# A change to a kernel

A Trainium2 kernel in raw Bass. Each change is traced through the code before it is run; then its result is given, and at the end why.

## The inputs

From the reference program:

~~~python
D_MODEL = 1024
BATCH = 1
SEQ = 512
DEPTH = 1
D_BRANCH = 512
N_BRANCHES = 3
EPS = 1e-6
GMLP_CHUNK = 128
GMLP_GROUPS = 4
GMLP_GDIM = D_BRANCH // GMLP_GROUPS
GLA_HEADS = 4
GLA_DK = D_BRANCH // 2 // GLA_HEADS
GLA_DV = D_BRANCH // GLA_HEADS
GLA_GATE_RANK = 16
GLA_GATE_TAU = 16.0
GLA_CHUNK = 64
DSA_HEADS = 4
DSA_HDIM = D_BRANCH // DSA_HEADS
DSA_IDX_HEADS = 4
DSA_IDX_DIM = 64
DSA_QBLOCK = 128
DSA_TOPK_MAX = 256
N_BUCKETS = 32
MAX_DISTANCE = 128
N_GROUPS = 4
EXPERTS_PER_GROUP = 4
N_EXPERTS = N_GROUPS * EXPERTS_PER_GROUP
D_EXPERT = 256
TOPK_IN_GROUP = 2
IN_SIZES = (
    D_BRANCH, D_BRANCH,
    GLA_HEADS * GLA_DK, GLA_HEADS * GLA_DK,
    GLA_HEADS * GLA_DV, GLA_HEADS * GLA_DV,
    GLA_GATE_RANK,
    DSA_HEADS * DSA_HDIM, DSA_HEADS * DSA_HDIM, DSA_HEADS * DSA_HDIM,
    DSA_IDX_HEADS * DSA_IDX_DIM, DSA_IDX_DIM, DSA_IDX_HEADS,
    N_BRANCHES * D_MODEL,
)
N_IN = sum(IN_SIZES)
N_META = 16
BLOCK_Q = 128
META_PAD = BLOCK_Q - N_META
def setup_inputs(seed=0):
    out = dict(first_inputs(seed))
    for name, value in second_inputs(seed + 1).items():
        if name != "x":
            out[name + "_2"] = value
    return out
def setup_inputs(seed=0):
    import zlib
    import numpy as np
    out = dict(_drawn_inputs(seed))
    spreads = {}
    factors = {'gmlp_ln_g': 4.503,
     'gmlp_ln_b': 22.964,
     'gmlp_b_s': 2.959,
     'gla_b_gate': 6.052,
     'gla_norm_g': 3.163,
     'dsa_qnorm_g': 8.0,
     'dsa_knorm_g': 8.0,
     'b_branch_gate': 4.775,
     'b_group': 51.369,
     'b_router': 44.499,
     'b_forget_2': 4.888,
     'g_ffn2_post_2': 3.684,
     'rel_bias': 4.629}
    for name, (base, spread) in spreads.items():
        noise = np.random.default_rng([zlib.crc32(name.encode()), seed]).standard_normal(out[name].shape)
        drawn = base * np.exp(spread * noise) if base else spread * noise
        out[name] = __import__('jax').numpy.asarray(drawn.astype(out[name].dtype))
    for name, factor in factors.items():
        out[name] = (out[name] * factor).astype(out[name].dtype)
    return out
~~~

## The kernel

This version passes the check below. Parts that the changes do not touch are left out, as marked.

~~~python
from contextlib import ExitStack
import numpy as np
import concourse.bass as bass
from concourse import mybir
F32 = mybir.dt.float32
F32R = mybir.dt.float32r
ALU = mybir.AluOpType
ACT = mybir.ActivationFunctionType
AX = mybir.AxisListType.X
P = 128
D = 1024
KT = D // P
SEQ = 512
# ... lines 14 to 19 left out
RING = 3
CH = 2048
SLOTS = 4
TOPK = 128
# ... lines 24 to 29 left out
D_FF = 2816
FF_UNITS = D_FF // 256
# ... lines 32 to 45 left out
class PsumWalk:
    def __init__(self, eng, ready, free):
        self.eng, self.ready, self.free = eng, ready, free
        self.g = 0
        self.more = 0
    def claim(self):
        if self.g >= SLOTS:
            self.eng.wait_ge(self.free[self.g % SLOTS], self.g // SLOTS + self.more)
# ... lines 54 to 57 left out
    def arrive(self):
        self.eng.wait_ge(self.ready[self.g % SLOTS], self.g // SLOTS + 1 + self.more)
# ... lines 60 to 63 left out
    def skip(self, n=1):
        self.g += n
    def wait_released(self, g):
        self.eng.wait_ge(self.free[g % SLOTS], g // SLOTS + 1 + self.more)
    def wait_made(self, g):
        self.eng.wait_ge(self.ready[g % SLOTS], g // SLOTS + 1 + self.more)
class Link:
    def __init__(self, eng, sem):
        self.eng, self.sem, self.n, self.more = eng, sem, 0, 0
# ... lines 73 to 76 left out
    def wait(self, n=None):
        self.eng.wait_ge(self.sem, (self.n if n is None else n) + self.more)
# ... lines 79 to 83 left out
def build(nc, a, one_hot, out):
    with ExitStack() as ctx:
# ... lines 86 to 93 left out
        B = BASE
        w_raw = at("w_raw", B, [RING, CH]); B += RING * CH * 4
        w_hi = at("w_hi", B, [RING, CH], F32R); B += RING * CH * 4
        w_lo = at("w_lo", B, [RING, CH], F32R); B += RING * CH * 4
# ... lines 98 to 170 left out
        bias_rev = ar("bias_rev", 8192, [4, SEQ])
# ... lines 172 to 217 left out
        dist_dram = nc.dram_tensor("dist_dram", (4, 640), F32, kind="Internal").ap()
        ready = [sem(f"psum_ready{s}") for s in range(SLOTS)]
        free = [sem(f"psum_free{s}") for s in range(SLOTS)]
        w_in_sem = [sem(f"chunk_landed{s}") for s in range(RING)]
        hi_done = sem("chunk_hi_done")
        split = sem("chunk_split")
        begun = sem("chunk_begun")
# ... lines 225 to 228 left out
        dist_out = sem("dist_out")
        bias_in = sem("bias_in")
# ... lines 231 to 269 left out
        gmlp_done = sem("gmlp_done")
# ... lines 271 to 282 left out
        n_ff, n_p2, n_m2 = 3 * FF_UNITS, 12, 12
        P2 = [("fm", CC2), ("fm", CC2 + 256), ("fm", CI2), ("fm", CI2 + 256), ("fm", CB2), ("fm", CB2 + 256),
              ("fm", K2), ("fm", K2 + 256), ("fm", Q2), ("fm", Q2 + 256), ("tm", V2), ("tm", V2 + 256)]
        NCHUNK = n_p1 + n_m1 + n_wo + n_moe + n_ff + n_p2 + n_m2 + n_wo + n_ff
        block = ctx.enter_context(nc.Block())
        @block.sync
        def _(sp):
            count = [0, 0]
            def load(src, shape_k, n, more=0):
                c = count[0]
                if c >= RING:
                    sp.wait_ge(split, c - RING + 1 + more)
                dst = w_raw[:, c % RING, :].rearrange("p (k n) -> p k n", k=shape_k)
                sp.dma_start(dst, src).then_inc(w_in_sem[c % RING], 16)
                count[0] += 1
            def cols(name, c0):
                load(wk(name)[:, :, c0:c0 + 256], KT, 256)
            def load_mod(n):
                if n >= 2:
                    sp.wait_ge(mod_used, n - 1)
                sp.dma_start(mod_raw[:, n % 2, :, :], wk("w_mod")[:, :, 256 * n:256 * n + 256]).then_inc(mod_in[n % 2], 16)
            def row(name, r, n, tile, src=None):
                s = src if src is not None else a[name].rearrange("a (r n) -> (a r) n", n=P)
                sp.dma_start(tile[r:r + n, :], s).then_inc(vec_in, 16)
            sp.dma_start(x_tok[:, :, :], a["x"][0].rearrange("(t p) d -> p t d", p=P)).then_inc(x_in, 16)
# ... lines 308 to 319 left out
            sp.dma_start(oh_sb[0:32, :], one_hot).then_inc(oh_in, 16)
            sp.dma_start(relb[0:32, :], a["rel_bias"]).then_inc(oh_in, 16)
            sp.dma_start(meta_sb[0:META, :], a["meta_tokens_2"]).then_inc(oh_in, 16)
            w1 = wk("w_in")
            sp.dma_start(w_small[:, :, 0:16], w1[:, :, G_A:G_A + 16]).then_inc(small_in, 16)
            sp.dma_start(w_small[:, :, 16:80], w1[:, :, D_IK:D_IK + 64]).then_inc(small_in, 16)
            sp.dma_start(w_small[:, :, 80:144], w1[:, :, D_IK:D_IK + 64]).then_inc(small_in, 16)
            sp.dma_start(w_small[:, :, 144:148], w1[:, :, D_IW:D_IW + 4]).then_inc(small_in, 16)
            sp.dma_start(w_gate2[0:16, :], a["gla_w_gate2"][0]).then_inc(small_in, 16)
            sp.dma_start(w_route[:, :, 0:4], wk("w_group")).then_inc(small_in, 16)
            sp.dma_start(w_route[:, :, 4:20], wk("w_router")).then_inc(small_in, 16)
            sp.dma_start(b_route[:, 0:4], a["b_group"][0:1, :].to_broadcast([P, 4])).then_inc(small_in, 16)
            sp.dma_start(b_route[:, 4:20], a["b_router"][0:1, :].to_broadcast([P, 16])).then_inc(small_in, 16)
            sp.dma_start(w_forget[:, :, :], wk("w_in_2")[:, :, F2:F2 + 8]).then_inc(small_in, 16)
            sp.dma_start(b_fox[0:8, 0:1], a["b_forget_2"].rearrange("a h -> h a")).then_inc(small_in, 16)
            for s in range(SLOTS):
                sp.wait_ge(ready[s], 2)
            for n in range(MOD1):
                load_mod(n)
            for c in range(RING):
                cols("w_in", P1[c][1])
            sp.wait_ge(dist_ready, 1)
            sp.dma_start(dist_dram, dist_sb[0:4, :]).then_inc(dist_out, 16)
            sp.wait_ge(ready[SMALL_TILE % SLOTS], SMALL_TILE // SLOTS + 1)
            m = MOD1
            for n, k in enumerate(MODS_AT):
                for _ in range(k):
                    load_mod(m)
                    m += 1
                if RING + n < n_p1:
                    cols("w_in", P1[RING + n][1])
            sp.wait_ge(mod_used, MODN)
            sp.dma_start(ws[:, :, :], a["gmlp_w_s"][0].rearrange("g t s -> t g s")).then_inc(gm_in, 16)
            sp.dma_start(ln_rows[:, 0, :], a["gmlp_ln_g"][0:1, :].to_broadcast([P, DB])).then_inc(gm_in, 16)
            sp.dma_start(ln_rows[:, 1, :], a["gmlp_ln_b"][0:1, :].to_broadcast([P, DB])).then_inc(gm_in, 16)
            sp.dma_start(bs_rows[:, :, :], a["gmlp_b_s"].rearrange("a g t -> a (g t)").to_broadcast([P, 4 * P])
                         .rearrange("p (g t) -> p g t", g=4)).then_inc(gm_in, 16)
            def merge_loads(w_gate, gate0, w_up, n_br):
                for mq in range(2):
                    c0 = count[0]
                    with sp.Fori(0, n_br) as n:
                        count[0] = c0
                        for j in range(2):
                            base = gate0 + 512 * mq + 256 * j
# ... lines 364 to 375 stand in the diff
                cols("w_out", 256 * j)
            def swiglu_loads(gate, up, down, units):
                load(gate(0), KT, 256)
                load(up(0), KT, 256)
                c0 = count[0]
                with sp.Fori(0, units - 1) as i:
                    count[0] = c0
                    load(gate(i + 1), KT, 256, i * 3)
                    load(up(i + 1), KT, 256, i * 3)
                    load(down(i), 2, D, i * 3)
                count[0] = c0 + 3 * (units - 1)
                load(down(units - 1), 2, D)
            swiglu_loads(lambda e: a["w_exp_gate"][0].rearrange("e (k p) f -> p e k f", p=P)[:, bass.ds(e, 1)].rearrange("p e k f -> p (e k) f"),
                         lambda e: a["w_exp_up"][0].rearrange("e (k p) f -> p e k f", p=P)[:, bass.ds(e, 1)].rearrange("p e k f -> p (e k) f"),
                         lambda e: a["w_exp_down"][0].rearrange("e (k p) f -> p e k f", p=P)[:, bass.ds(e, 1)].rearrange("p e k f -> p (e k) f"),
                         N_EXP)
            def ffn_loads(w_i, w_o):
                swiglu_loads(lambda e: wk(w_i)[:, :, bass.ds(e * 256, 256)],
                             lambda e: wk(w_i)[:, :, bass.ds(e * 256 + D_FF, 256)],
                             lambda e: wk(w_o)[:, bass.ds(e * 2, 2), :], FF_UNITS)
            ffn_loads("w_ffn1_in_2", "w_ffn1_out_2")
            for _, c0 in P2:
                cols("w_in_2", c0)
            for mq in range(2):
                for n in range(2):
                    for j in range(2):
                        cols("w_in_2", GA2 + D * n + 512 * mq + 256 * j)
                    load(wk(("w_attn_branch_2", "w_conv_branch_2")[n])[:, :, 512 * mq:512 * mq + 512], BT, 512)
            for j in range(4):
                cols("w_out_2", 256 * j)
            ffn_loads("w_ffn2_in_2", "w_ffn2_out_2")
            assert count[0] == NCHUNK
            for t in range(NTOK):
                sp.wait_ge(o_ready, 2 * (t + 1))
                sp.dma_start(out[0, P * t:P * t + P, :], o_tok[:, t, :]).then_inc(out_done, 16)
            sp.wait_ge(out_done, 16 * NTOK)
        @block.gpsimd
        def _(pool):
            pool.memset(ident[:, :], 0.0).then_inc(consts, 1)
            pool.memset(ones[:, :], 1.0).then_inc(consts, 1)
            pool.memset(outside[:, :], 0.0).then_inc(consts, 1)
            pool.memset(eps[:, 0:1], EPS).then_inc(consts, 1)
            pool.memset(eps[:, 1:2], 1.0).then_inc(consts, 1)
            pool.wait_ge(consts, 5)
            pool.affine_select(out=ident[:, :], in_=ident[:, :], compare_op=ALU.not_equal, fill=1.0, base=0,
                               pattern=[[-1, P]], channel_multiplier=1).then_inc(consts, 1)
            pool.affine_select(out=tri[:, :], in_=ones[:, :], compare_op=ALU.is_ge, fill=0.0, base=0,
                               pattern=[[1, P]], channel_multiplier=-1).then_inc(consts, 1)
# ... lines 424 to 434 stand in the diff
                split_chunk(c, c)
            rounds = (NCHUNK - RING) // RING
            with pool.Fori(0, rounds) as i:
                for s in range(RING):
                    split_chunk(RING + s, s, i)
            for c in range(RING * (rounds + 1), NCHUNK):
                split_chunk(c, c % RING)
        @block.tensor
        def _(pe):
            W = PsumWalk(pe, ready, free)
            mm = nc.tensor.matmul
            cur = {"c": 0, "more": 0}
            def begin_chunk():
                c = cur["c"]
                pe.wait_ge(split, c + 1 + cur["more"])
                cur["c"] += 1
                cur["fresh"] = True
                return c % RING
            def product(o, l, r, **k):
                ins = mm(o, l, r, **k)
                if cur["fresh"]:
                    ins.then_inc(begun, 1)
                    cur["fresh"] = False
                return ins
            def three(outs, lhs, rhs, first, last):
                for n, (l, r) in enumerate(((0, 0), (0, 1), (1, 0))):
                    for o, cs in outs:
                        ins = product(o, lhs[l], rhs[r][:, cs], start=first and n == 0, stop=last and n == 2)
                return ins
            def outs_of(s, T):
                return [(PS[:, s, b, 0:n], slice(c0, c0 + n)) for b, (c0, n) in enumerate(halves(T))]
            def fm_chunk(nk, mt, rh, rl_, T):
                s_w = begin_chunk()
                hi = w_hi[:, s_w, :].rearrange("p (k n) -> p k n", k=nk)
                lo = w_lo[:, s_w, :].rearrange("p (k n) -> p k n", k=nk)
                for m in range(mt):
                    s = W.claim()
                    for k in range(nk):
                        cs = slice(P * m, P * m + P)
                        ins = three(outs_of(s, T), (hi[:, k, cs], lo[:, k, cs]), (rh(k), rl_(k)), k == 0, k == nk - 1)
# ... lines 475 to 477 left out
            def tm_chunk(tiles):
                s_w = begin_chunk()
                hi = w_hi[:, s_w, :].rearrange("p (k n) -> p k n", k=KT)
                lo = w_lo[:, s_w, :].rearrange("p (k n) -> p k n", k=KT)
                for t_0, tn in tiles:
                    s = W.claim()
                    for k in range(KT):
                        for n, (l, r) in enumerate(((HH, hi), (HH, lo), (HL, hi))):
# ... lines 486 to 489 left out
            def norm(T):
                s = W.claim()
                for k in range(KT):
                    hcount["sq"] += 1
                    pe.wait_ge(sq_ready, hcount["sq"])
                    for b, (c0, n) in enumerate(halves(T)):
                        ins = mm(PS[:, s, b, 0:n], ones[:, :], Hf[:, k, c0:c0 + n], start=k == 0, stop=k == KT - 1)
# ... lines 497 to 533 left out
            for c0, n in ((0, 16), (16, 128)):
                s = W.claim()
                for k in range(KT):
                    ins = mm(PS[0:n, s, 0, :], w_small[:, k, c0:c0 + n], Hf[:, k, 0:SEQ], start=k == 0, stop=k == KT - 1)
# ... lines 538 to 546 left out
            for n, (kind, _) in enumerate(P1):
# ... lines 548 to 560 left out
                for _ in range(MODS_AT[n]):
# ... lines 562 to 574 left out
            def head_norms(n):
                for _ in range(n):
# ... lines 577 to 581 left out
            def attention(combos, logits, keys, pr, pT, values, o):
                for n in range(len(combos) + 1):
# ... lines 584 to 586 left out
                    if n >= 1:
# ... lines 588 to 592 left out
                        for c0, kt, kn in keys(i):
                            bank, col = (0, P * kt) if kt < 4 else (1, 0)
                            ins = nc.tensor.transpose(PS[0:kn, s, bank, col:col + P], pr[:, par, c0:c0 + kn], ident[:, :])
# ... lines 596 to 599 left out
                        for j, (c0, kt, kn) in enumerate(ks):
# ... lines 601 to 655 left out
            def merge(n_br, yh, yl, t0_):
                rh_, rl_ = h_operands(t0_, SEQ)
                for mq in range(2):
                    c0, g0 = cur["c"], W.g
                    def body(n, n_static):
                        for _ in range(2):
                            fm_chunk(KT, 2, rh_, rl_, SEQ)
                        if n_static is not None:
                            if mq == 0 and n_static == 0:
                                ycount["yl"] += BT * n_br
                                pe.wait_ge(yl_ready, ycount["yl"])
                        fm_chunk(BT, 4, lambda k: yk(yh, n, k), lambda k: yk(yl, n, k), SEQ)
                    def yk(y, n, k):
                        if isinstance(n, int):
                            return y[:, BT * n + k, :]
                        return y[:, bass.ds(n * BT + k, 1), :].rearrange("p a n -> p (a n)")
                    body(0, 0)
                    with pe.Fori(0, n_br - 1) as i:
                        cur["c"], W.g = c0 + 3, g0 + 8
                        cur["more"], W.more = i * 3, i * 2
                        body(i + 1, None)
                    cur["c"], W.g = c0 + 3 * n_br, g0 + 8 * n_br
                    cur["more"], W.more = 0, 0
            merge(3, YH, YL, 0)
            def out_projection():
                await_h()
                rh_, rl_ = h_operands(0, SEQ)
                for _ in range(4):
# ... lines 684 to 703 left out
            def swiglu(units, T, t0_):
                rh_, rl_ = h_operands(t0_, T)
                base = units_done["n"]
                def up():
                    fm_chunk(KT, 2, rh_, rl_, T)
                    fm_chunk(KT, 2, rh_, rl_, T)
                def down(n, par, more=0):
                    pe.wait_ge(moe_act, base + n + 1 + more)
                    fm_chunk(2, KT, lambda k: ah[:, par, k, 0:T], lambda k: al[:, par, k, 0:T], T)
                up()
                c0, g0 = cur["c"], W.g
                pairs = (units - 1) // 2
                with pe.Fori(0, pairs) as i:
                    cur["c"], W.g = c0, g0
                    cur["more"], W.more = i * 6, i * 6
                    for par in range(2):
                        up()
                        down(par, par, i * 2)
                cur["c"], W.g = c0 + 6 * pairs, g0 + 24 * pairs
                cur["more"], W.more = 0, 0
                for n in range(2 * pairs, units):
                    if n + 1 < units:
                        up()
                    down(n, n % 2)
                units_done["n"] += units
            swiglu(N_EXP, SEQ, 0)
            norm(TALL)
            await_h()
            swiglu(FF_UNITS, TALL, 0)
# ... lines 733 to 736 left out
            for k in range(KT):
                for b, (c0, n) in enumerate(halves(TALL)):
                    ins = mm(PS[0:8, s, b, 0:n], w_forget[:, k, :], Hf[:, k, c0:c0 + n], start=k == 0, stop=k == KT - 1)
# ... lines 740 to 742 left out
            for kind, c0 in P2:
                if kind == "tm":
                    tm_chunk(tok5)
                elif c0 in (CB2, CB2 + 256, Q2, Q2 + 256):
# ... lines 747 to 749 left out
            def fox_logits(s, i, h):
                b = 64 * (h % 2)
                n_all = META + P * (i + 1)
                for bank, c0, n in ((0, 0, min(512, n_all)), (1, 512, n_all - 512)):
                    if n > 0:
                        mm(PS[:, s, bank, 0:n], q2[b:b + 64, h // 2, P * i:P * i + P], k2[b:b + 64, h // 2, c0:c0 + n],
                           start=True, stop=False)
                        ins = mm(PS[:, s, bank, 0:n], ident[b:b + 8, b + h:b + h + 1].to_broadcast([8, P]), negF[b:b + 8, c0:c0 + n],
# ... lines 758 to 766 left out
            attention(combos2, fox_logits, lambda i: [(0, 4, META)] + [(META + P * j, j, P) for j in range(i + 1)],
                      pr2, pT2, lambda kt, kn, h: v2[0:kn, kt, 64 * h:64 * h + 64],
                      lambda s, h: PS[64 * (h % 2):64 * (h % 2) + 64, s, 0, 0:P])
            merge(2, YH2, YL2, META)
            out_projection()
            norm(SEQ)
            norm(SEQ)
            await_h()
            swiglu(FF_UNITS, SEQ, 0)
            norm(SEQ)
            pe.wait_ge(r_done, 1)
            for t in range(NTOK):
                for half in range(2):
                    s = W.claim()
                    for k in range(4):
                        ins = nc.tensor.transpose(PS[:, s, 0, P * k:P * k + P],
                                                  R[:, 4 * half + k, META + P * t:META + P * t + P], ident[:, :])
                    W.made(ins)
            assert cur["c"] == NCHUNK
        @block.scalar
        def _(act):
            W = PsumWalk(act, ready, free)
            L = Link(act, act_link)
            af = nc.scalar.activation
            n_ = {"hraw": 0, "hh": 0, "hn": 0, "lg": 0, "ysrc": 0, "merged": 0, "std": 0}
            def ps(s, T=SEQ):
                return PS[:, s, 0, 0:T] if T <= 512 else PS[:, s, 0:2, 0:T // 2]
            def sv(ap, T):
                return ap if T <= 512 else ap.rearrange("p (b n) -> p b n", b=2)
            def evac(out_, func=ACT.Copy, src=None, **k):
                s = W.arrive()
                W.release(af(out_, ps(s) if src is None else src(s), func, **k))
            def norm(T, shift=None, split=True):
                s = W.arrive()
                W.release(af(sv(rs[:, 0:T], T), ps(s, T), ACT.Sqrt, scale=1.0 / D, bias=eps[:, 0:1]))
                if not split:
                    return
                for k in range(KT):
                    n_["hraw"] += 1
                    act.wait_ge(hraw_ready, n_["hraw"])
# ... lines 807 to 812 stand in the diff
                W.release(ins)
            W.skip(2)
            s = W.arrive()
            W.release(af(R[:, :, 0:META], PS[:, s, 0, 0:KT * META].rearrange("p (k t) -> p k t", t=META), ACT.Copy))
            W.skip(1)
            act.wait_ge(cols_ready, 1)
# ... lines 819 to 824 stand in the diff
            def tm(dst, c0, func=ACT.Copy):
                for t in range(NTOK):
                    evac(dst[:, t, c0:c0 + 256], func, src=lambda s: PS[:, s, 0, 0:256])
            def fm(dst, m0, func=ACT.Copy):
                for m in range(2):
                    evac(dst[:, m0 + m, :], func)
            plan = {D_IQ: lambda: fm(iq, 0), A_V: lambda: tm(v, 0, ACT.Gelu_apprx_tanh),
                    A_V + 256: lambda: tm(v, 256, ACT.Gelu_apprx_tanh), A_U: lambda: fm(u, 0, ACT.Gelu_apprx_tanh),
                    A_U + 256: lambda: fm(u, 2, ACT.Gelu_apprx_tanh), G_V: lambda: tm(gv, 0), G_V + 256: lambda: tm(gv, 256),
                    G_Q: lambda: fm(gq, 0), G_K: lambda: fm(gk, 0), G_R: lambda: fm(gr, 0, ACT.Silu),
# ... lines 835 to 840 stand in the diff
                if n == 0:
                    for x in range(12):
                        if x >= 2:
                            act.wait_ge(relu_used, x - 1)
                        s = W.arrive()
                        w = (x // 4 + 2) * P
                        W.release(af(relu_s[:, x % 2, 0:w], PS[:, s, 0, 0:w], ACT.Relu))
                W.skip(MODS_AT[n])
            evac(wsT[:, :, :], src=lambda s: PS[:, s, 0, :].rearrange("p (g t) -> p g t", g=4))
            act.wait_ge(var_ready, 1)
            af(rstd[:, :], mv[:, :, 1], ACT.Sqrt, bias=eps[:, 0:1]).then_inc(std_ready, 1)
            W.skip(4)
            def head_norms(count):
                for _ in range(count):
                    n = n_["hn"]
                    if n >= 2:
                        act.wait_ge(hn_done, n - 1)
                    s = W.arrive()
                    W.release(af(rsh[:, n % 2, :], ps(s), ACT.Sqrt, scale=1.0 / P, bias=eps[:, 0:1]))
                    n_["hn"] += 1
            def attention(combos, width, lg, pr, scale, pT, keys, dst, o):
                for n in range(len(combos) + 1):
                    if n < len(combos):
                        i, h = combos[n]
                        W.skip(1)
                        n_["lg"] += 1
                        act.wait_ge(lg_ready, n_["lg"])
                        w = width(i)
                        c = n % 32
                        af(pr[:, n % 2, 0:w], lg[:, n % 2, 0:w], ACT.Exp, bias=nmax[:, c:c + 1], scale=scale,
                           accum_out=den[:, c:c + 1]).then_inc(p_ready, 1)
                    if n >= 1:
                        i, h = combos[n - 1]
                        s = W.arrive()
                        par = (n - 1) % 2
                        nb = i + 1
                        if keys:
                            L.mark(af(pT[0:META, par, 4, :], PS[0:META, s, 1, 0:P], ACT.Copy))
# ... lines 879 to 884 stand in the diff
                      lambda i, h: dq[:, h, P * i:P * i + P], lambda s, h: PS[:, s, 0, 0:P])
            for j in range(2):
                s = W.arrive()
                W.release(af(Bc[:, j, :], ps(s), ACT.Identity, bias=C1[:, V1["gla_b_gate"] + j:V1["gla_b_gate"] + j + 1]))
                W.wait_released(W.g - 1)
                tt = (t0, t1)[j]
                L(af(tt[:, :], Bc[:, j, :], ACT.Abs))
                L(af(tt[:, :], tt[:, :], ACT.Exp, scale=-1.0))
                af(tt[:, :], tt[:, :], ACT.Ln, bias=eps[:, 1:2]).then_inc(gla_act, 1)
            seq = 0
            for j in range(2):
                for _ in range(7):
                    seq += 1
                    act.wait_ge(exp_arg, seq)
                    b = (t0, t1, t2)[(seq - 1) % 3]
                    if (seq - 1) % 7 >= 3:
                        q = (seq - 1) % 7 - 3
                        bb = b[:, :].rearrange("p (c t) -> p c t", c=8)[:, :, SUB * q:CHUNK]
                    else:
                        bb = b[:, :]
                    af(bb, bb, ACT.Exp, scale=1.0 / 16).then_inc(gla_act, 1)
                W.skip(2)
                s = W.arrive()
                W.release(af(kkT[:, j, :, :], PS[:, s, 0, :].rearrange("p (t d) -> p t d", t=NTOK), ACT.Copy))
            act.wait_ge(exp_arg, seq + 1)
            af(ebl[:, :, :], ebl[:, :, :], ACT.Exp, scale=1.0 / 16).then_inc(gla_act, 1)
            W.skip(7)
            for h in range(4):
                evac(og[:, h, :].rearrange("p (c b t) -> p b c t", b=2, t=CHUNK),
                     src=lambda s: PS[:, s, :, 0:SEQ // 2].rearrange("p b (c t) -> p b c t", t=CHUNK))
            head_norms(4)
            def merge(srcs, yh, sg_, n_br, bias):
                n_["ysrc"] += 1
                act.wait_ge(y_src, n_["ysrc"])
                for n, y in enumerate(srcs):
                    af(yh[:, n, :], y, ACT.Copy).then_inc(yh_ready, 1)
                for mq in range(2):
# ... lines 922 to 933 stand in the diff
                    with act.Fori(0, n_br - 1) as i:
# ... lines 935 to 942 stand in the diff
                act.wait_ge(merged_ready, n_["merged"])
                for k in range(KT):
                    af(HH[:, k, 0:SEQ], Hf[:, k, 0:SEQ], ACT.Copy).then_inc(hh_ready, 1)
            n_["yl"] = 12
            bcol = V1["b_branch_gate"]
            def gate_bias(n, m):
                if isinstance(n, int):
                    return C1[:, bcol + KT * n + m:bcol + KT * n + m + 1]
                return C1[:, bass.ds(n * KT + bcol + m, 1)]
# ... lines 952 to 957 stand in the diff
            act.wait_ge(ex_ready, 1)
            L.mark(af(rt[:, 0, :, :], rt[:, 0, :, :], ACT.Exp))
            af(rt[:, 15, :, 0:1], rt[:, 15, :, 0:1], ACT.Exp).then_inc(ex_done, 1)
# ... lines 961 to 989 stand in the diff
            swiglu(FF_UNITS, TALL)
            norm(TALL, split=False)
            norm(TALL)
            s = W.arrive()
            W.release(af(fz[0:8, 0, :].rearrange("p (b n) -> p b n", b=2), PS[0:8, s, 0:2, 0:TALL // 2], ACT.Identity,
                         bias=b_fox[0:8, 0:1]))
            W.wait_released(W.g - 1)
            L(af(fz[0:8, 1, :], fz[0:8, 0, :], ACT.Abs))
# ... lines 998 to 1012 stand in the diff
            act.wait_ge(negF_ready, 1)
            act.dma_start(negF[64:72, :], negF[0:8, :]).then_inc(negF_twice, 16)
            combos2 = [(i, h) for i in range(NTOK) for h in range(8)]
            attention(combos2, lambda i: META + P * (i + 1), lg2, pr2, 0.125, pT2, True,
                      lambda i, h: ya2[64 * (h % 2):64 * (h % 2) + 64, h // 2, P * i:P * i + P],
                      lambda s, h: PS[64 * (h % 2):64 * (h % 2) + 64, s, 0, 0:P])
# ... lines 1019 to 1028 stand in the diff
                    s = W.arrive()
                    ins = af(o_tok[:, t, 512 * half:512 * half + 512], ps(s), ACT.Copy)
                    W.release(ins)
                    W.wait_released(W.g - 1)
                    act.sem_inc(o_ready, 1)
        @block.vector
        def _(dve):
            W = PsumWalk(dve, ready, free)
            L = Link(dve, dve_link)
            v_ = nc.vector
            tt, ts, stt = v_.tensor_tensor, v_.tensor_scalar, v_.scalar_tensor_tensor
            n_ = {"hh": 0, "mod": 0, "hn": 0, "p": 0, "y": 0}
            def ps(s, T=SEQ):
                return PS[:, s, 0, 0:T] if T <= 512 else PS[:, s, 0:2, 0:T // 2]
            def sv(ap, T):
                return ap if T <= 512 else ap.rearrange("p (b n) -> p b n", b=2)
            def h_lo(T):
                for k in range(KT):
                    n_["hh"] += 1
                    dve.wait_ge(hh_ready, n_["hh"])
                    tt(HL[:, k, 0:T], Hf[:, k, 0:T], HH[:, k, 0:T].bitcast(F32), ALU.subtract).then_inc(hl_ready, 1)
            def norm(T, src, gain, post=None):
                for k in range(KT):
                    tt(Hf[:, k, 0:T], src(k), src(k), ALU.mult).then_inc(sq_ready, 1)
                W.wait_released(W.g)
                W.skip()
                L(v_.reciprocal(rs[:, 0:T], rs[:, 0:T]))
                for k in range(KT):
                    ins = stt(Hf[:, k, 0:T], src(k), gain(k), rs[:, 0:T], ALU.mult, ALU.mult)
                    if post is None:
                        ins.then_inc(hraw_ready, 1)
                    else:
                        L.mark(ins)
                if post is not None:
                    L.wait()
                    for k in range(KT):
                        L.mark(tt(post(k), post(k), Hf[:, k, 0:T], ALU.add))
                    L.wait()
                else:
                    h_lo(T)
# ... lines 1069 to 1082 left out
            W.skip(KT)
# ... lines 1084 to 1089 left out
            W.skip(1)
# ... lines 1091 to 1107 left out
            def adaptive_gain(dst, sc0, g0):
                L(stt(dst[:, :], modc[:, sc0:sc0 + KT], 1.0, C1[:, g0:g0 + KT], ALU.add, ALU.mult))
# ... lines 1110 to 1112 left out
            W.skip(3)
            L(ts(keep0[:, :], outside[:, :], 0.0, BIG, ALU.is_ge, ALU.mult))
            rounds = [(i, r) for i in (1, 2, 3) for r in range(TOPK // 8)]
            done_mods = MOD1
            for n, (kind, _) in enumerate(P1):
                now = MODS_AT[n]
                for _ in range(now):
                    mod_products()
                W.skip(2 if kind == "fm" else NTOK)
                if n == 0:
                    for x in range(12):
# ... lines 1124 to 1126 left out
                        W.skip()
# ... lines 1128 to 1137 left out
                if n >= 1:
                    for i, r in rounds[4 * (n - 1):4 * n]:
# ... lines 1140 to 1143 left out
                for _ in range(now):
# ... lines 1145 to 1155 left out
            W.skip()
# ... lines 1157 to 1160 left out
            for t in range(NTOK):
                L.mark(ts(v[:, t, :], v[:, t, :], mv[:, t, 0:1], rstd[:, t:t + 1], ALU.subtract, ALU.mult))
# ... lines 1163 to 1178 left out
            dve.sem_inc(gmlp_done, 1)
            def head_norms(items):
                for x in range(len(items) + 1):
# ... lines 1182 to 1186 left out
                    if x >= 1:
# ... lines 1188 to 1190 left out
                        W.skip()
# ... lines 1192 to 1200 left out
            def attention(combos, logits, pr, scale, width):
                for n in range(len(combos) + 1):
# ... lines 1203 to 1209 left out
                    if n >= 1:
# ... lines 1211 to 1218 left out
                        W.skip(2)
            def dsa_logits(par, i, h):
                w = (i + 1) * P
                L(stt(bm[:, 0:w], keep[i][:, :], -BIG, bias_rev[:, h, 0:w][:, ::-1], ALU.add, ALU.add))
# ... lines 1223 to 1227 left out
            dve.wait_ge(bias_in, 64)
# ... lines 1229 to 1237 left out
            for j in range(2):
                W.skip(1)
                tj = (t0, t1)[j]
                dve.wait_ge(gla_act, j + 1)
                L(stt(tj[:, :], Bc[:, j, :], 0.0, tj[:, :], ALU.min, ALU.subtract))
# ... lines 1243 to 1249 left out
            for j in range(2):
                Bj = Bc[:, j, :]
                for x in range(8):
                    if x < 7:
# ... lines 1254 to 1258 left out
                        elif x == 1:
                            ins = tt(chunks(b), chunks(Bj)[:, :, CHUNK - 1:CHUNK].to_broadcast([P, 8, CHUNK]), chunks(Bj), ALU.subtract)
                        elif x == 2:
                            subs = Bj.rearrange("p (c t) -> p c t", t=SUB)
                            ins = tt(b.rearrange("p (c t) -> p c t", t=SUB), subs[:, :, SUB // 2 - 1:SUB // 2].to_broadcast([P, SEQ // SUB, SUB]),
                                     subs, ALU.subtract)
                        else:
                            q = x - 3
                            pv = SUB * q + SUB // 2 - 1
                            ins = tt(chunks(b)[:, :, SUB * q:CHUNK], chunks(Bj)[:, :, SUB * q:CHUNK],
                                     chunks(Bj)[:, :, pv:pv + 1].to_broadcast([P, 8, CHUNK - SUB * q]), ALU.subtract)
# ... lines 1270 to 1294 left out
                W.skip(1)
# ... lines 1296 to 1309 left out
            g0 = W.g
            W.skip(4)
            head_norms([(og[:, h, :], C1[:, gn:gn + 1], (lambda g=g0 + h: W.wait_released(g)),
                         (lambda h=h: L.mark(tt(gr[:, h, :], gr[:, h, :], og[:, h, :], ALU.mult)))) for h in range(4)])
            L.wait()
            def merge(srcs, yh, yl, sg_, mt, n_br):
# ... lines 1316 to 1319 left out
                for n, y in enumerate(srcs):
                    n_["y"] += 1
                    dve.wait_ge(yh_ready, n_["y"])
                    tt(yl[:, n, :], y, yh[:, n, :].bitcast(F32), ALU.subtract).then_inc(yl_ready, 1)
                for mq in range(2):
                    g0 = W.g
                    def body():
                        W.skip(4)
# ... lines 1328 to 1335 left out
                    with dve.Fori(0, n_br - 1) as i:
                        W.g = g0 + 8
                        W.more, L.more = i * 2, i * 4
                        body()
                    W.g = g0 + 8 * n_br
                    W.more = L.more = 0
                    L.n += 4 * (n_br - 2)
# ... lines 1343 to 1374 left out
            L(tt(r(0), gl, bc(r(1, 0, 1)), ALU.subtract))
# ... lines 1376 to 1386 left out
            L(tt(r(15, 0, 1), r(7, 1, 2), r(7, 0, 1), ALU.subtract))
# ... lines 1388 to 1402 left out
            W.skip(1)
            W.skip(N_EXP)
            units_done = {"n": 0}
            def swiglu(units, T, weight=None):
                for k in range(KT):
                    L.mark(v_.memset(yacc[:, k, 0:T], 0.0))
                L.wait()
                base = units_done["n"]
                def up(n, par, more=0):
                    W.skip(2)
                    for m in range(2):
                        s = W.arrive()
                        W.wait_released(W.g - 2)
                        f = actf[:, m, 0:T]
                        W.release(tt(sv(f, T), ps(s, T), sv(sg[:, m, 0:T], T), ALU.mult))
                        W.wait_released(W.g - 1)
                        if weight is not None:
                            L(tt(f, f, weight(n), ALU.mult))
                        L(v_.tensor_copy(ah[:, par, m, 0:T], f))
                        ins = tt(al[:, par, m, 0:T], f, ah[:, par, m, 0:T].bitcast(F32), ALU.subtract)
                        if m == 1:
                            ins.then_inc(moe_act, 1)
                def down():
                    for m in range(KT):
                        s = W.arrive()
                        y = sv(yacc[:, m, 0:T], T)
                        W.release(tt(y, y, ps(s, T), ALU.add))
                up(0, 0)
                pairs = (units - 1) // 2
                g0, l0 = W.g, L.n
                per = 4 if weight is None else 8
                with dve.Fori(0, pairs) as i:
                    W.g, L.n = g0, l0
                    W.more, L.more = i * 6, i * per
                    for par in range(2):
                        up(i * 2 + (par + 1), 1 - par, i * 2)
                        down()
                W.g, L.n = g0 + 24 * pairs, l0 + per * pairs
                W.more = L.more = 0
                for n in range(2 * pairs, units):
                    if n + 1 < units:
                        up(n + 1, (n + 1) % 2)
                    down()
                units_done["n"] += units
                for b in range(1, 5):
                    W.wait_released(W.g - b)
            def routing(n):
                if isinstance(n, int):
                    return comb[:, n, :]
                return comb[:, bass.ds(n, 1), :].rearrange("p a n -> p (a n)")
            for b in range(1, 5):
                W.wait_released(W.g - b)
            swiglu(N_EXP, SEQ, routing)
# ... lines 1456 to 1466 left out
            swiglu(FF_UNITS, TALL)
            norm(TALL, lambda k: yacc[:, k, 0:TALL], lambda k: gain1[:, k:k + 1], post=every)
            norm(TALL, every, c2(2))
            W.skip(1)
            dve.wait_ge(gla_act, 2 + seq + 1 + 1)
            L(stt(fz[0:8, 1, :], fz[0:8, 0, :], 0.0, fz[0:8, 1, :], ALU.min, ALU.subtract))
            L(v_.memset(fz[0:8, 0, :], 1.0))
            L(v_.tensor_tensor_scan(negF[0:8, :], fz[0:8, 0, :], fz[0:8, 1, :], 0.0, ALU.mult, ALU.subtract))
            L(ts(negF[0:8, :], negF[0:8, :], float(8), None, ALU.mult))
            dve.sem_inc(negF_ready, 1)
            W.skip(4)
# ... lines 1478 to 1491 left out
            W.skip(4 + 4 + 10)
# ... lines 1493 to 1515 left out
            swiglu(FF_UNITS, SEQ)
# ... lines 1517 to 1542 left out
~~~

## The check

Each version is built for the chip and then run in the instruction-level simulator with its race detector on. The run must end, and the outputs must be finite and agree with the reference within bounds. A version can fail by a data race, a semaphore race, a deadlock, NaN or inf, wrong values, a read of memory that it has not written, or a refusal by the build. The simulator fills memory that was never written with NaN and refuses most reads of bytes that still belong to an earlier tile. The race detector takes semaphore waits and drains, with what follows from them, as order. Queue order serves between TensorE's matmuls and transposes, except in the row-tile case below; on another engine it does not order a compute instruction's write after an earlier compute instruction's read, whatever the distance. It also counts as data races, when nothing orders them, two engines on one PSUM bank and 32-partition quadrant, reads included; two matmuls from different row tiles of one tiling mode into one bank and quadrant; and two Pool instructions in which different Q7 cores both read or both write the same 16 partitions, the cores being counted from each operand's start partition. A wait on an engine's compute instruction covers its earlier compute instructions. Most reads of SBUF or PSUM bytes last written under another tensor's name are refused, padding included.

## Change 1, to the kernel above

~~~diff
--- before.py
+++ after.py
@@ -364,12 +364,6 @@
                             load(wk(w_gate)[:, :, bass.ds(n * D + base, 256)], KT, 256, n * 3)
                         load(w_up(n, mq), BT, 512, n * 3)
                     count[0] = c0 + 3 * n_br
-            def finish_mod_reads():
-                sp.wait_ge(dist_out, 16)
-                sp.wait_ge(gmlp_done, 1)
-                for h in range(4):
-                    sp.dma_start(bias_rev[:, h, :], bass.AP(dist_dram.tensor, 640 * h, [[1, P], [1, SEQ]])).then_inc(bias_in, 16)
-            finish_mod_reads()
             merge_loads("w_in", GATES, lambda n, mq: a["w_branch"][0].rearrange("b (k p) n -> p b k n", p=P)[
                 :, bass.ds(n, 1), :, 512 * mq:512 * mq + 512].rearrange("p b k n -> p (b k) n"), 3)
             for j in range(4):
@@ -424,11 +418,6 @@
             pool.affine_select(out=outside[:, :], in_=outside[:, :], compare_op=ALU.is_ge, fill=OUTSIDE, base=0,
                                pattern=[[-1, P]], channel_multiplier=1).then_inc(consts, 1)
             def split_chunk(c, s, more=0):
-                pool.wait_ge(w_in_sem[s], 16 * (c // RING + 1) + more * 16)
-                if c >= RING:
-                    pool.wait_ge(begun, c - 1 + more * RING)
-                pool.tensor_tensor(w_lo[:, s, 0:1], w_raw[:, s, 0:1], w_raw[:, s, 0:1], ALU.subtract)
-                pool.tensor_copy(w_hi[:, s, :], w_raw[:, s, :]).then_inc(hi_done, 1)
                 pool.wait_ge(hi_done, c + 1 + more * RING)
                 pool.tensor_tensor(w_lo[:, s, :], w_raw[:, s, :], w_hi[:, s, :].bitcast(F32), ALU.subtract).then_inc(split, 1)
             for c in range(RING):
@@ -807,6 +796,17 @@
                     if shift is not None:
                         L(af(Hf[:, k, 0:T], Hf[:, k, 0:T], ACT.Identity, bias=shift(k)))
                     af(HH[:, k, 0:T], Hf[:, k, 0:T], ACT.Copy).then_inc(hh_ready, 1)
+            hi = {"c": 0, "rounds": 0}
+            def next_hi():
+                c = hi["c"]
+                if c >= NCHUNK:
+                    return
+                rounds = hi["rounds"]
+                act.wait_ge(w_in_sem[c % RING], 16 * (c // RING + 1) + rounds * 16)
+                if c >= RING:
+                    act.wait_ge(begun, c - 1 + rounds * RING)
+                af(w_hi[:, c % RING, :], w_raw[:, c % RING, :], ACT.Copy).then_inc(hi_done, 1)
+                hi["c"] += 1
             for k in range(KT):
                 s = W.arrive()
                 ins = af(R[:, k, META:TALL], ps(s), ACT.Copy)
@@ -819,6 +819,8 @@
             af(c_act[:, :], C1[:, V1["c"]:V1["c"] + KT], ACT.Silu).then_inc(cact_ready, 1)
             W.skip(MOD1)
             norm(SEQ, lambda k: modc[:, k:k + 1])
+            next_hi()
+            next_hi()
             evac(ga[0:16, 0:SEQ], src=lambda s: PS[0:16, s, 0, :])
             evac(ik[:, :])
             evac(iw[:, :, :], src=lambda s: PS[:, s, 0, 0:16].rearrange("p (t h) -> p t h", h=4))
@@ -835,6 +837,7 @@
                     G_R + 256: lambda: fm(gr, 2, ACT.Silu), D_Q: lambda: fm(dq, 0), D_Q + 256: lambda: fm(dq, 2),
                     D_K: lambda: fm(dk, 0), D_K + 256: lambda: fm(dk, 2), D_V: lambda: tm(dv, 0), D_V + 256: lambda: tm(dv, 256)}
             for n, (_, c0) in enumerate(P1):
+                next_hi()
                 if n == 15:
                     act.wait_ge(relu_used, 12)
                 plan[c0]()
@@ -879,6 +882,10 @@
                         W.release(af(pT[:, par, 0:nb, :], PS[:, s, 0, 0:nb * P].rearrange("p (k t) -> p k t", t=P), ACT.Copy))
                         s = W.arrive()
                         W.release(af(dst(i, h), o(s, h), ACT.Copy))
+            act.wait_ge(dist_out, 16)
+            act.wait_ge(gmlp_done, 1)
+            for h in range(4):
+                act.dma_start(bias_rev[:, h, :], bass.AP(dist_dram.tensor, 640 * h, [[1, P], [1, SEQ]])).then_inc(bias_in, 16)
             head_norms(8)
             combos1 = [(i, h) for i in range(NTOK) for h in range(4)]
             attention(combos1, lambda i: (i + 1) * P, lg1, pr1, 1.0, pT1, False,
@@ -922,12 +929,16 @@
                     g0 = W.g
                     def body(n):
                         for m in range(4):
+                            if m % 2 == 0:
+                                next_hi()
                             if not (mq == 0 and isinstance(n, int)):
                                 W.wait_released(g_base[0] - 4 + m)
                             k = {} if bias is None else {"bias": bias(n, 4 * mq + m)}
                             evac(sg_[:, m, :], ACT.Sigmoid, **k)
+                        next_hi()
                         W.skip(4)
                     g_base = [g0]
+                    c0 = hi["c"]
                     if mq == 0:
                         act.wait_ge(yl_ready, n_["yl"])
                     body(0)
@@ -935,8 +946,10 @@
                         W.g = g0 + 8
                         g_base[0] = g0 + 8
                         W.more = i * 2
+                        hi["c"], hi["rounds"] = c0 + 3, i
                         body(i + 1)
                     W.more = 0
+                    hi["c"], hi["rounds"] = c0 + 3 * n_br, 0
                     W.g = g0 + 8 * n_br
             def merged_split():
                 n_["merged"] += 1
@@ -952,6 +965,8 @@
             merge([u[:, k, :] for k in range(4)] + [gr[:, k, :] for k in range(4)] + [dq[:, k, :] for k in range(4)],
                   YH, sg1, 3, gate_bias)
             merged_split()
+            for _ in range(4):
+                next_hi()
             W.skip(8)
             norm(SEQ, lambda k: modc[:, 24 + k:25 + k])
             W.skip(1)
@@ -961,29 +976,35 @@
             evac(combT[0:16, :], src=lambda s: PS[0:16, s, 0, :])
             for e in range(N_EXP):
                 evac(comb[:, e, :])
-            def swiglu(units, T):
+            def swiglu(units, T, last=False):
                 def gates(waits):
                     b = W.g
+                    next_hi()
                     for m in range(2):
                         if waits:
                             W.wait_released(b - 10 + m)
                         s = W.arrive()
                         W.release(af(sv(sg[:, m, 0:T], T), ps(s, T), ACT.Silu))
+                    next_hi()
                     W.skip(2)
                 gates(False)
-                g0 = W.g
+                g0, c0 = W.g, hi["c"]
                 W.wait_released(g0 - 2)
                 W.wait_released(g0 - 1)
-                pairs = (units - 1) // 2
+                pairs = (units - 1) // 2 - last
                 with act.Fori(0, pairs) as i:
                     W.g, W.more = g0, i * 6
+                    hi["c"], hi["rounds"] = c0, i * 2
                     for _ in range(2):
                         gates(True)
+                        next_hi()
                         W.skip(KT)
                 W.g, W.more = g0 + 24 * pairs, 0
+                hi["c"], hi["rounds"] = c0 + 6 * pairs, 0
                 for n in range(2 * pairs, units):
                     if n + 1 < units:
                         gates(True)
+                    next_hi()
                     W.skip(KT)
             swiglu(N_EXP, SEQ)
             norm(TALL)
@@ -998,15 +1019,24 @@
             L(af(fz[0:8, 1, :], fz[0:8, 1, :], ACT.Exp, scale=-1.0))
             af(fz[0:8, 1, :], fz[0:8, 1, :], ACT.Ln, bias=eps[0:8, 1:2]).then_inc(gla_act, 1)
             for m in range(4):
+                if m % 2 == 0:
+                    next_hi()
                 s = W.arrive()
                 W.release(af(sv(pc[:, m, :], TALL), ps(s, TALL), ACT.Copy))
-            W.skip(8)
+            for _ in range(4):
+                next_hi()
+                W.skip(2)
             for m in range(4):
+                if m % 2 == 0:
+                    next_hi()
                 s = W.arrive()
                 W.release(af(sv(k2[:, m, :], TALL), ps(s, TALL), ACT.Copy))
             for m in range(4):
+                if m % 2 == 0:
+                    next_hi()
                 evac(q2[:, m, :])
             for c0 in (0, 256):
+                next_hi()
                 for t in range(5):
                     n = P if t < 4 else META
                     evac(v2[0:n, t, c0:c0 + 256], src=lambda s: PS[0:n, s, 0, 0:256])
@@ -1019,10 +1049,12 @@
             n_["yl"] += 8
             merge([ya2[:, k, :] for k in range(4)] + [yc2[:, k, :] for k in range(4)], YH2, sg2, 2, None)
             merged_split()
+            for _ in range(4):
+                next_hi()
             W.skip(8)
             norm(SEQ, split=False)
             norm(SEQ)
-            swiglu(FF_UNITS, SEQ)
+            swiglu(FF_UNITS, SEQ, last=True)
             norm(SEQ, split=False)
             for t in range(NTOK):
                 for half in range(2):
~~~

### Trace

1. The hunks in order.
 - sync: `finish_mod_reads` goes (waits on `dist_out` and `gmlp_done`, four DMAs into `bias_rev`, `bias_in`).
 - gpsimd: `split_chunk` loses its waits on `w_in_sem` and `begun`, a one-column write of `w_lo`, and the copy into `w_hi` with `hi_done`.
 - scalar: `next_hi` is new (reads `w_raw`, writes `w_hi`, increments `hi_done`).
 - scalar: two `next_hi()` after the first norm, and one per P1 chunk.
 - scalar: the four `bias_rev` DMAs, with both waits, before `head_norms(8)`.
 - scalar: three calls per merge body, and `hi["c"]`/`hi["rounds"]` set around the loop.
 - scalar: four calls after each `merged_split()`.
 - scalar: `swiglu` gets three calls per unit and a `last` flag.
 - scalar: twelve calls in P2; the last swiglu gets `last=True`.

2. Legality. `af(w_hi[...], w_raw[...], ACT.Copy)` is SBUF to SBUF, 2048 columns, fp32 in and F32R out. The kernel writes `HH`, also used through `.bitcast(F32)`, by the same form. The low part is the residual of whatever ScalarE rounded to, so hi+lo remains a valid split. The DMA has no cast, so a ScalarE-issued queue can carry it; the repeating source rows are allowed, since the Trainium skill's DMA page lets a source repeat.

3. Is the Pool still ordered after the landing of `w_raw`? ScalarE waits `16 * (c // RING + 1)` on the slot, copies, then increments `hi_done`. Pool waits `hi_done >= c + 1`. For c=4: slot 1, 32, then `hi_done >= 5`. The landing reaches Pool through that wait.

4. Can `w_hi` or `w_lo` be overwritten under TensorE? For c=3 ScalarE waits `begun >= 2`: chunk 1's first matmul is complete, and so are all of chunk 0's before it. Pool writes `w_lo` only after `hi_done >= 4`, which follows that wait. Pool's own old read of `w_hi` slot 0 and write of `w_lo` slot 0 end in `split`, which TensorE waited on before chunk 0. Reads and same-engine rewrites are thus ordered by semaphores. A reload of `w_raw` waits for `split`, which follows `hi_done`, so ScalarE's read is covered too. The one-column write removed from Pool carried no result; its bytes were rewritten by the full subtract.

5. Semaphore values. `hi_done` has only ScalarE as incrementer, one per chunk in order. In the merge loop `rounds=i` adds 16 per slot and 3 to `begun`, matching three chunks. In swiglu `rounds = i * 2` adds 32 and 6, matching six chunks. A slot's next DMA needs `split` from the previous use, so no two loads share a slot semaphore in flight.

6. Call count. Two before P1, then one per chunk: ScalarE leads TensorE by two. Merge 1 has 2·3·3=18, out 4, experts 2+42+4=48, FFN 2+30+1=33, P2 2+4+2+2+2=12, merge 2 12, out 4. The last swiglu has base f with f+32 the final chunk. It enters at f+2; `gates(False)` takes f+2 and f+3; four pairs take f+4..f+27; the tail n=8 takes f+28..f+30, n=9 takes f+31, f+32, and the rest return by `c >= NCHUNK`. Without `last`, the static index in the loop would not see the end. All chunks are split exactly once.

7. Does a wait on `begun` inside ScalarE lock against its own evacuations? P1 trip n handles c=n+2 and needs chunk n begun. Chunk n was split two trips before, and its first claim needs slots already evacuated by trip n-1 or by VectorE. At n=0, chunk 2 waits `begun >= 1`; chunks 0 and 1 were copied before the small evacuations, waiting only for loads issued before `dist_ready`. No cycle in these trips.

8. Loads for those calls: at trip n, chunk n+2 = RING+(n-1) is issued after `load_mod` of trips up to n-1, which need VectorE's products of those trips at most. VectorE makes them at the head of each trip and needs nothing of ScalarE's trip n. This closes for all but the last two trips.

9. The last two trips want the first two merge chunks, which sync issues after `sp.wait_ge(mod_used, MODN)`. Formerly `gmlp_done` also stood there; left in place it would lock, because VectorE's gmlp follows ScalarE's P1, so moving it is needed. Could `mod_used` lock? Only if `MODS_AT` is nonzero in the very last trip and VectorE is held in the previous trip by a mod tile that needs ScalarE's blocked evacuation, as after a four-tile `tm` chunk. `MODS_AT` and the order of `P1` are left out. This cannot be settled, and is not shown as a fault.

10. The moved bias DMAs. ScalarE waits `dist_out >= 16` and `gmlp_done >= 1`, the same waits. `gmlp_done` comes from VectorE after its mod products, so the dropped program-order wait on `mod_used` is still covered. VectorE's gmlp needs `wsT` and `std_ready`, both issued earlier by ScalarE; its four gmlp tiles are skipped by ScalarE, and `gmlp_done` is raised before VectorE's `head_norms`. `bias_in >= 64` still covers all four DMAs.

11. Merge body, chunk base b. m=0: c=b+2 waits chunk b, whose slots VectorE frees using earlier gates (in the second merge's first body the tiles before are attention's transposes and outputs, which ScalarE itself has already released). m=2: c=b+3 waits chunk b+1. After four gates: c=b+4 waits chunk b+2, which claims slots ScalarE has just released and, first time, `yl_ready`, already satisfied. The loop sets `c0 + 3` with `rounds=i`, and afterwards `c0 + 3 * n_br`. The four out-projection calls wait for chunks o..o+3; TensorE needs `HH` and `HL`, produced from `merged_split` already issued, and VectorE evacuates those tiles. It closes.

12. Swiglu, base e. The first `gates` call c=e+2 waits chunk e; the next, c=e+3, waits the up chunk e+1. Loop first trip: e+4 waits gate 1, e+5 waits up 1, e+6 waits down 0 (chunk e+4), which needs `moe_act` from VectorE's unit 0, whose gates were already released. Next, e+7 waits chunk e+5, after all eight down tiles, freed by VectorE once unit 1's `sg` exists, already written. A middle pair repeats this with +6. In the tail the order is the same. No cycle.

13. P2, base p. CC2 calls p+2, p+3 wait chunks p, p+1. The four skipped chunks' calls wait p+2..p+5, evacuated by VectorE; part of that VectorE code is left out, but ScalarE's `fz` work that VectorE waits on is issued earlier. K2, Q2, V2 wait p+6..p+11. For p+11, all five tiles of p+10 must go, and ScalarE has issued those evacuations.

14. Weighing: ordering is transitive through `hi_done`, counts match, and the printed schedule always places a copy two chunks ahead. The riskiest new access is ScalarE's write of `w_hi`, closed by `act.wait_ge(begun, c - 1 + rounds * RING)`. The remaining doubt is a deadlock at the end of P1 through `mod_used`, resting on unseen constants. Forecast: the version passes.

Verdict before the run: it passes the check (chance of passing: 77 in 100).

### Result

The version passed the check.

## Why change 1 passed

A near version deadlocked:

~~~text
DeadlockException: Deadlock detected!
simulate(): machine quiescent with 17 timeline(s) still parked — deadlock:
  core 0 I-12700: parked on SemWait { wait: SyncWait { sync_type: semaphore, id: 105, ant_name: Some("psum_free1"), wait_mode: sem_ge_imm, wait_value: Some(222), wait_reg: None }, receive_overhead_ns: 7 }
  core 0 I-12735: parked on SemWait { wait: SyncWait { sync_type: semaphore, id: 96, ant_name: Some("barrier_Pool_Activation_PE_DVE_SP_gather"), wait_mode: sem_ge_imm, wait_value: Some(4), wait_reg: None }, receive_overhead_ns: 8 }
[cut]
~~~

From that version to this one:

~~~diff
--- before.py
+++ after.py
@@ -977,5 +977,5 @@
             for e in range(N_EXP):
                 evac(comb[:, e, :])
-            def swiglu(units, T):
+            def swiglu(units, T, last=False):
                 def gates(waits):
                     b = W.g
@@ -992,5 +992,5 @@
                 W.wait_released(g0 - 2)
                 W.wait_released(g0 - 1)
-                pairs = (units - 1) // 2
+                pairs = (units - 1) // 2 - last
                 with act.Fori(0, pairs) as i:
                     W.g, W.more = g0, i * 6
@@ -1055,5 +1055,5 @@
             norm(SEQ, split=False)
             norm(SEQ)
-            swiglu(FF_UNITS, SEQ)
+            swiglu(FF_UNITS, SEQ, last=True)
             norm(SEQ, split=False)
             for t in range(NTOK):
~~~

The place most easily broken is the end of the last `swiglu`. `FF_UNITS` is 11, so `(units - 1) // 2` is 5. Call its first chunk f; f+33 is `NCHUNK`. ScalarE enters at f+2, `gates(False)` takes f+2 and f+3, and each loop trip takes six more.

With five trips the loop covers f+4 to f+33, one chunk too many. The guard `if c >= NCHUNK` runs once, while the body is emitted, on a static `c` of at most f+9, so it cannot stop the last trip. There `next_hi` waits on `w_in_sem` for a load that sync never issues.

`pairs = (units - 1) // 2 - last` leaves four trips, f+4 to f+27. The Python tail takes f+28 to f+32, and there the guard sees the real index.

The near version differs only in `last`, and its run ended in `Deadlock detected!`. The printed park on `psum_free1` at 222 is likely an engine waiting for a PSUM release that the stopped ScalarE never makes; the printed part does not name ScalarE's own wait. The rule comes from the code: a Python guard inside `Fori` is decided at emission.

On a chip. No chip run of this version is shown, and a pass in the simulator leaves that open.

The trace in hindsight. Step 6 decided it: it counted the last `swiglu` and stated that without `last` the static index would miss the end, which is the near version's fault.

Step 7 is false at "At n=0, chunk 2 waits `begun >= 1`": `if c >= RING` skips that wait for c=2, and the first is `begun >= 2` at n=1, c=3. Its conclusion stands.

Step 9 left a deadlock through `mod_used` open, on the left-out `MODS_AT` and `P1` order; the pass settles that for the simulator. Steps 10 and 13 rested partly on left-out VectorE lines, and no fault showed there. Step 13 also overstates at "all five tiles of p+10 must go": `claim` waits only for the tile four before, so the first claim of p+11 needs the first two of those five released. Step 11's "whose slots VectorE frees using earlier gates" does not hold in the first body of the first merge, where the tiles before are head norms that ScalarE itself has already released. Both conclusions stand.

To carry over. When work that runs ahead of its consumer is placed inside a `Fori`, compute the run-time index of the last trip against the total, because a Python `if` in the body tests only the static index. Peel the final trips where the lead would pass the end.
